# A change to a kernel

A Trainium2 kernel in Tile. Each change is traced through the code before it is run; then its result is given, and at the end why.

## The inputs

From the reference program:

~~~python
D_MODEL = 1024
BATCH = 1
SEQ = 512
DEPTH = 2
GRID_W = 64
HEAD_DIM = 64
NA_HEADS = D_MODEL // 128
NA_WIDTH = NA_HEADS * HEAD_DIM
NA_KH_MAX = 8
NA_KW = 16
GQA_HEADS = D_MODEL // 128
GQA_KV_HEADS = max(1, GQA_HEADS // 4)
GQA_WIDTH = GQA_HEADS * HEAD_DIM
GQA_KV_WIDTH = GQA_KV_HEADS * HEAD_DIM
Q_BLOCK = 128
ROPE_THETA = 10000.0
ROPE_AXIS_DIM = HEAD_DIM // 2
SG_WIDTH = D_MODEL // 2
SG_GROUPS = SG_WIDTH // HEAD_DIM
SG_CHUNK = 128
N_BRANCH = 3
LN_EPS = 1e-5
RMS_EPS = 1e-6
DEEPNORM_ALPHA = (2.0 * DEPTH) ** 0.25
DEEPNORM_BETA = (8.0 * DEPTH) ** -0.25
IN_SPLITS = (NA_WIDTH, NA_WIDTH, NA_WIDTH, NA_WIDTH,
             GQA_WIDTH, GQA_KV_WIDTH, GQA_KV_WIDTH, GQA_WIDTH,
             SG_WIDTH, SG_WIDTH, SG_WIDTH,
             N_BRANCH * D_MODEL)
IN_WIDTH = 4 * NA_WIDTH + 2 * GQA_WIDTH + 2 * GQA_KV_WIDTH + 3 * SG_WIDTH + N_BRANCH * D_MODEL
N_GROUPS = 4
GROUP = D_MODEL // N_GROUPS
CHUNK = 64
HGRN_HEADS = 4
GLA_HEADS = 4
RWKV_HEADS = 4
def setup_inputs(seed=0):
    out = dict(first_inputs(seed))
    for name, value in second_inputs(seed + 1).items():
        if name != "x":
            out[name + "_2"] = value
    return out
def setup_inputs(seed=0):
    import zlib
    import numpy as np
    out = dict(_drawn_inputs(seed))
    spreads = {}
    factors = {'b_in': 4.33,
     'na_rpb': 8.0,
     'q_norm_g': 8.0,
     'k_norm_g': 8.0,
     'sg_ln_g': 8.0,
     'sg_ln_b': 8.0,
     'sg_b': 8.0,
     'w_br_b': 2.959,
     'ln1_g_2': 3.01,
     'ln1_b_2': 3.04,
     'ln2_g_2': 3.436,
     'ln2_b_2': 3.371,
     'hgrn_lb_logits_2': 4.635,
     'hgrn_norm_g_2': 8.0,
     'gla_gate_w2_2': 3.397,
     'gla_gate_b_2': 6.887,
     'gla_norm_g_2': 8.0,
     'rwkv_w2_2': 7.446,
     'rwkv_a0_2': 6.412,
     'rwkv_k_k_2': 8.0,
     'rwkv_k_a_2': 8.0,
     'rwkv_r_k_2': 8.0,
     'rwkv_lnx_g_2': 8.0,
     'rwkv_lnx_b_2': 8.0,
     'rwkv_v0_2': 8.0,
     'rwkv_v1_2': 3.709,
     'rwkv_v2_2': 3.435}
    for name, (base, spread) in spreads.items():
        noise = np.random.default_rng([zlib.crc32(name.encode()), seed]).standard_normal(out[name].shape)
        drawn = base * np.exp(spread * noise) if base else spread * noise
        out[name] = jnp.asarray(drawn.astype(out[name].dtype))
    for name, factor in factors.items():
        out[name] = (out[name] * factor).astype(out[name].dtype)
    return out
~~~

## The kernel

This version passes the check below. Parts that the changes do not touch are left out, as marked.

~~~python
from contextlib import ExitStack, nullcontext
from itertools import chain
from types import SimpleNamespace
import numpy as np
import concourse.bass as bass
import concourse.tile as tile
from concourse import mybir
F32 = mybir.dt.float32
F32R = mybir.dt.float32r
I32 = mybir.dt.int32
U32 = mybir.dt.uint32
AF = mybir.ActivationFunctionType
ALU = mybir.AluOpType
AX = mybir.AxisListType
PSUM = bass.MemoryType.PSUM
P = 128
D = 1024
S = 512
KT = D // P
# ... lines 20 to 23 left out
CW = 256
N_C = 47
W_N = 1024
W_BUFS = 4
# ... lines 28 to 33 left out
V = 1.2
PC = (9.6, 8, 4)
RW = 58
PF, PS = (0, 1), (0,)
EA = {2: (0,), 4: (1,)}
AV = (1,)
WA = (38, 73)
WB = (64, 172)
# ... lines 42 to 54 stand in the diff
NA_K0 = (0, 0, 1, 2)
NA_K1 = (2, 3, 4, 4)
def _pack(w, width):
    k, n = w.shape
    kt = k // P
    nch = n // width
    return np.ascontiguousarray(
        w.reshape(kt, P, nch, width).transpose(2, 1, 0, 3).reshape(nch, P, kt * width))
def _cols(v):
    return np.ascontiguousarray(v.reshape(-1, P).T)
def _na_index():
    t = np.arange(S)
    col, row = t // 8, t % 8
    start = np.clip(col - 8, 0, 48)
    idx = np.zeros((P, 896), np.int64)
    for a, off in ((1, 0), (0, 384), (3, 640)):
# ... lines 71 to 73 left out
        co = np.clip(col[None, k] - col[q, None] + 15, 0, 30)
        ok = (col[None, k] >= start[q, None]) & (col[None, k] < start[q, None] + 16)
        idx[:, off:off + len(k)] = np.where(ok, ro * 31 + co, 15 * 31)
    return idx
def _rope_tables():
    t = np.arange(S)
    row = (t // 64).astype(np.float32)
    col = (t % 64).astype(np.float32)
    e = -np.arange(0, 32, 2, dtype=np.float32) / np.float32(32)
    fr = (np.float32(10000.0) ** e).astype(np.float32)
    ang = np.concatenate([row[:, None] * fr, col[:, None] * fr], -1).astype(np.float64)
# ... lines 85 to 90 left out
def _consts():
    ident = np.eye(P, dtype=np.float32)
# ... lines 93 to 97 left out
    return np.ascontiguousarray(np.concatenate([ident, swap, blk, c, s], 1))
GQ_HEADS = [0, 4, 1, 5, 2, 6, 3, 7]
def _gq(cols):
    return np.concatenate([cols[..., h * 64:(h + 1) * 64] for h in GQ_HEADS], -1)
def _in_order(w):
    g = lambda a, b: w[..., a:b]
    gates = w[..., 4864:]
    return np.concatenate(
# ... lines 106 to 110 left out
def host_arrays(inp):
    a = {}
    a["x"] = inp["x"].reshape(S, D)
# ... lines 114 to 118 left out
    for l in range(DEPTH):
        a[f"w1_{l}"] = _pack(_in_order(inp["w_in"][l]), CW)
        br = inp["w_br_b"][l]
        brb = np.concatenate([br[h * 64:(h + 1) * 64] for h in GQ_HEADS], 0)
        for i, w in enumerate((inp["w_br_a"][l], inp["w_br_c"][l], brb)):
            a[f"wbr_{l}_{i}"] = _pack(w, 512)
        a[f"wo1_{l}"] = _pack(inp["w_out"][l], CW)
        pad = np.concatenate(
# ... lines 127 to 133 left out
        rows += [inp["ln_post_g"][l], inp["ln_post_b"][l], inp["b_out"][l],
                 b[C_SGU * P:(C_SGV + 4) * P],
                 np.concatenate([inp["sg_ln_g"][l], inp["sg_ln_b"][l]])]
# ... lines 137 to 140 left out
    vec += [np.concatenate([_cols(lbl[l]) for l in range(DEPTH)], 1), _invf()]
    for l in range(DEPTH):
        a[f"w2_{l}"], a[f"w2m_{l}"], a[f"w2t_{l}"] = _in2(inp["w_in_2"][l])
        a[f"wo2_{l}"] = _pack(inp["w_out_2"][l].reshape(KT, P, D)[list(Y_ORDER)].reshape(D, D), 512)
        mu = inp["rwkv_mu_2"][l]
        v0 = inp["rwkv_v0_2"][l - 1] if l else np.zeros(256, np.float32)
        vec += [_cols(mu[:1024]), np.concatenate([mu[1024:].reshape(32, 1), z(96)])]
# ... lines 148 to 161 left out
    gate_up = lambda g, u: np.concatenate(
        [w for m in range(11) for w in (g[:, m * P:(m + 1) * P], u[:, m * P:(m + 1) * P])], 1)
    fg, fu, fd = (inp[f"ffn_w_{n}_2"][0] for n in ("gate", "up", "down"))
    for i in range(2):
        cs = slice(1408 * i, 1408 * (i + 1))
        a[f"fgu_{i}"] = _pack(gate_up(fg[:, cs], fu[:, cs]), CW)
# ... lines 168 to 176 stand in the diff
    a["rows"] = np.ascontiguousarray(np.stack(rows))
    return a
def _invf():
    half = np.arange(32, dtype=np.float32)
    f = (np.float32(10000.0) ** (-half / np.float32(32))).astype(np.float32)
    return np.tile(f, 4).reshape(P, 1)
def _in2(w):
    g = lambda a, n: w[:, a:a + n]
    feat = np.concatenate(
# ... lines 186 to 188 left out
    misc = np.concatenate([g(2832, 32), g(1536, 16)], 1)
    tok = np.concatenate([g(512, 256), g(1280, 256), g(3376, 256)], 1)
    return _pack(feat, CW), _pack(misc, 48)[0], _pack(tok, CW)
# ... lines 192 to 194 left out
Y_ORDER = (0, 1, 4, 5, 2, 3, 6, 7)
LEVELS = (1, 2, 4, 8, 16, 32, 64)
def _consts2():
# ... lines 198 to 212 left out
    before = (i[:, None] < i[None]).astype(np.float64)
    f = np.concatenate([perm, blk, cen, strict, incl, reset, sign, sign] + ret + [before], 1)
    f = f.astype(np.float32)
    m = [_level(1)] + [_level(s).T for s in LEVELS]
    return np.ascontiguousarray(f), np.ascontiguousarray(np.concatenate(m, 1).astype(np.float32))
# ... lines 218 to 224 left out
V2 = {"mu": 0, "w0": 9, "a0": 11, "kk": 13, "ka": 15, "rk": 17, "lxg": 19, "lxb": 21, "v0": 23, "hng": 25,
      "gng": 26, "ggb": 27}
R2_L = R_L + 5 * DEPTH
T_R, T_K, T_V, T_WA, T_G, T_HF, T_HQ, T_LQ, T_LK, T_LR, T_HG, T_RQ, T_RK, T_RG = (
    0, 2, 4, 6, 7, 8, 10, 12, 13, 14, 16, 18, 20, 22)
def weave(*streams):
    live = [[g, float(total), 0.0] for g, total in streams]
    while live:
        s = min(live, key=lambda x: x[2] / x[1])
        try:
            s[2] += next(s[0])
        except StopIteration:
            live.remove(s)
class Ahead:
    def __init__(self):
        self.todo = []
    def __call__(self, f, *args):
        self.todo.append([lambda: f(*args)])
        if len(self.todo) > LAG:
            self.first()
    def also(self, f):
        self.todo[-1].append(f)
    def first(self):
        for f in self.todo.pop(0):
            f()
    def flush(self):
        while self.todo:
            self.first()
class K:
    def __init__(self, ctx, tc, aps):
        self.tc, self.nc, self.aps = tc, tc.nc, aps
# ... lines 256 to 261 left out
        self.dp = pool("dp", bufs=1, space=bass.MemoryType.DRAM)
        nc = self.nc
        x = [[lambda t=t, j=j: self.load(aps["x"][t * P:(t + 1) * P, j * S:(j + 1) * S], "H") for j in range(2)]
             for t in range(4)]
        self.H = [[f() for f in y] for y in x[:2]]
        self.norm_begin(0, 1)
        self.H += [[f() for f in y] for y in x[2:]]
        cst = self.cp.tile([P, 384], F32, name="cst")
        nc.sync.dma_start(cst, aps["cst"][:, :384])
        self.ident, self.swap, self.blk = cst[:, 0:128], cst[:, 128:256], cst[:, 256:384]
# ... lines 272 to 282 left out
        self.hd = [self.dp.tile([S, S], F32, name=f"hd{j}") for j in range(2)]
    def act(self, out, src, f, **kw):
        if f == AF.Ln and not self.log_exp:
            with self.tc.issue_after(self.last_act):
                self.nc.scalar.preload_act_table_set("natural_log_exp_and_others")
        if f in (AF.Ln, AF.Tanh, AF.Silu, AF.Sin):
            self.log_exp = f == AF.Ln
        i = self.nc.scalar.activation(out, src, f, **kw)
        self.last_act = i.ins
        return i
    def bank(self, tag, bufs=2):
        return self.ps.tile([P, 512], F32, name=tag, tag=tag, bufs=bufs)
    def c(self, name="c", dt=F32):
        return self.xp.tile([P, S], dt, name=name, tag="C", bufs=N_C)
    def cs(self, n, name="c", dt=F32):
        return [self.c(name, dt) for _ in range(n)]
    def load(self, src, name="ld"):
        t = self.c(name)
        n = src.shape[1]
        self.nc.sync.dma_start(t[:, :n], src)
        return t
    def row(self, i):
        src = self.aps["rows"]
        out = []
        for h in range(2):
            t = self.c("row")
            self.nc.sync.dma_start(t, bass.AP(tensor=src.tensor, offset=src.offset + i * D + h * S, ap=[[0, P], [1, S]]))
            out.append(t)
        return out
    def weights(self, src, kt, width):
        nc = self.nc
        out = []
        per = max(1, W_N // width)
        for k0 in range(0, kt, per):
            n = min(per, kt - k0) * width
            raw = self.wp.tile([P, W_N], F32, name="wr", tag="wr", bufs=W_RAW)
            hi = self.wp.tile([P, W_N], F32R, name="wh", tag="wh", bufs=W_BUFS)
            lo = self.wp.tile([P, W_N], F32R, name="wl", tag="wl", bufs=W_BUFS)
            nc.sync.dma_start(raw[:, :n], src[:, k0 * width:k0 * width + n])
            nc.scalar.copy(hi[:, :n], raw[:, :n])
            ins, free, held = self.behind
            self.behind = (ins, free - 1, held - (free <= 0))
            with self.tc.issue_after(ins) if free <= 0 < held else nullcontext():
                nc.vector.tensor_sub(lo[:, :n], raw[:, :n], hi[:, :n].bitcast(F32))
            for c in range(0, n, width):
                out.append((hi[:, c:c + width], lo[:, c:c + width]))
        return out
    def mm3(self, out, lh, ll, rh, rl, first, last):
        mm = self.nc.tensor.matmul
        mm(out, lh, rh, start=first, stop=False)
        mm(out, lh, rl, start=False, stop=False)
        mm(out, ll, rh, start=False, stop=last)
    def split(self, hi, lo, src, scale=None):
        nc = self.nc
        if scale is None:
            nc.scalar.copy(hi, src)
            return nc.vector.tensor_sub(lo, src, hi.bitcast(F32))
        else:
            nc.scalar.mul(hi, src, scale)
            nc.vector.scalar_tensor_tensor(lo, src, scale, hi.bitcast(F32), op0=ALU.mult, op1=ALU.subtract)
    def proj_f(self, w, c0, hT, kt=KT):
# ... lines 344 to 359 left out
    def norm_begin(self, ng, nb, bo=None, keep=None, spill=False, tags="tsatsamt", pool=()):
        banks = [{"t": "tp", "s": "sc", "a": "av", "m": "mm"}[c] for c in tags]
        self.ln = SimpleNamespace(g=self.row(ng), b=self.row(nb), bo=None if bo is None else self.row(bo),
                                  keep=keep, spill=spill, tags=banks, tp={}, pool=pool, late=None,
# ... lines 364 to 366 left out
    def norm_rows(self, t, st, apply=True):
        nc, ln, H = self.nc, self.ln, self.H
# ... lines 369 to 376 left out
    def norm_apply(self, t):
        nc, ln, H = self.nc, self.ln, self.H
# ... lines 379 to 387 left out
        ln.late = t
        if t == 3:
            self.norm_late()
    def norm_late(self):
        nc, ln, H = self.nc, self.ln, self.H
        t, ln.late = ln.late, None
# ... lines 394 to 400 left out
    def norm_transpose(self, t, ks=range(7)):
# ... lines 402 to 407 left out
    def norm_end(self):
        nc, ln, H = self.nc, self.ln, self.H
# ... lines 410 to 439 left out
        nc, aps = self.nc, self.aps
# ... lines 441 to 453 left out
    def tmp(self, name="tmp"):
        return self.xp.tile([P, S], F32, name=name, tag="tmp", bufs=TMPB)
# ... lines 456 to 464 left out
        self.act(s, src, AF.Exp, scale=-1.0, bias=mn[:, j:j + 1], accum_out=sm[:, j:j + 1])
    def hybrid(self, l, hT):
        nc, aps = self.nc, self.aps
# ... lines 468 to 494 left out
        def both(x):
# ... lines 496 to 501 left out
        def twice(x):
            hi, lo = self.cs(2, "kh", F32R), self.c("kl", F32R)
# ... lines 504 to 509 left out
        def na_attention():
            ahead = Ahead()
            nxt = both(nq[0]), *twice(nk[0])
            for i in range(4):
                av = self.bank("av")
                qs, kh, kl = nxt
                for u in range(2):
# ... lines 517 to 524 left out
                    for a in range(4):
                        k0, k1 = NA_K0[a] * P, NA_K1[a] * P
# ... lines 527 to 646 left out
        mg = []
        def branch(n, y, zc):
# ... lines 649 to 657 left out
            for m in range(KT):
# ... lines 659 to 661 left out
                if m % 4 == 0:
                    wb = self.weights(aps[f"wbr_{l}_{n}"][m // 4], 4, 512)
                o = self.proj_f(wg, (m % 2) * P, hT)
                yield BY[1]
                g = self.tmp()
                self.act(g, o, AF.Tanh, scale=0.5, bias=hbcol(gc))
                pb = self.bank("mm")
                for kk in range(4):
                    cs = slice((m % 4) * P, (m % 4) * P + P)
                    self.mm3(pb, wb[kk][0][:, cs], wb[kk][1][:, cs], yh[kk], yl[kk], kk == 0, kk == 3)
                if n == 0:
                    nc.vector.scalar_tensor_tensor(mg[m], g, 1.0, pb, op0=ALU.add, op1=ALU.mult)
                else:
                    nc.vector.scalar_tensor_tensor(g, g, 1.0, pb, op0=ALU.add, op1=ALU.mult)
                    nc.vector.tensor_add(mg[m], mg[m], g)
# ... lines 677 to 679 left out
        for _ in branch(2, yb, C_GQZ):
            pass
        mT = (xp.tile([P, KT, S], F32R, name="mh", tag="hh"), xp.tile([P, KT, S], F32R, name="ml", tag="hl"))
        for m in range(KT):
            self.split(mT[0][:, m, :], mT[1][:, m, :], mg[m], 0.5)
# ... lines 685 to 687 left out
        for js in ((0,), (1,), (2, 3)):
            w = [self.weights(aps[f"wo1_{l}"][j], KT, CW) for j in js]
            for t in range(4):
                for j, wj in zip(js, w):
                    self.add_resid(st, t, j, self.proj_t(wj, CW, t, mT))
# ... lines 693 to 695 left out
    def av_step(self, av, r, a, pt, sm, nb, v):
# ... lines 697 to 700 left out
        tp = self.bank("tp")
        for b in range(nb):
            nc.tensor.transpose(tp[:, b * P:(b + 1) * P], pt[:, b * P:(b + 1) * P], self.ident)
        pT = self.tmp()
        if a in AV:
            nc.scalar.copy(pT[:, :n], tp[:, :n])
# ... lines 707 to 710 left out
    def second_block(self, hT):
        nc, aps = self.nc, self.aps
# ... lines 713 to 719 left out
        for c0 in range(0, 8 * P, S):
            nc.gpsimd.tensor_copy(msk[:, c0:c0 + S], self.load(aps["msk2"][:, c0:c0 + S]))
# ... lines 722 to 724 left out
        for h in (slice(0, 64), slice(64, P)):
            nc.gpsimd.tensor_copy(m64[h], msk[h, :7 * P].rearrange("p (n c) -> p n c", c=P)[:, :, h])
            nc.gpsimd.tensor_copy(self.ident64[h], self.ident[h, h])
# ... lines 728 to 730 left out
        for name, val in (("m_rms", RMS_EPS), ("m_ln", LN_EPS), ("m_lnx", 64e-5), ("one", 1.0),
                          ("b15", 15 * float(np.log(2.0)))):
# ... lines 733 to 758 left out
    def rotary_tables(self):
        nc, aps = self.nc, self.aps
        src = aps["pos"]
        pi = self.c("posi", I32)
        nc.sync.dma_start(pi, bass.AP(tensor=src.tensor, offset=src.offset, ap=[[0, P], [1, S]]))
# ... lines 764 to 769 left out
        for period in (two_pi * 4096.0, two_pi, two_pi):
            parts, rest = [], period
            for _ in range(4):
                m, e = np.frexp(rest)
                p = float(np.ldexp(np.round(m * 2 ** 7), int(e) - 7))
                parts.append(p)
                rest -= p
            nc.vector.tensor_scalar(n, ang, float(1.0 / period), magic, op0=ALU.mult, op1=ALU.add)
# ... lines 778 to 782 left out
        half = float(np.pi / 2)
# ... lines 784 to 804 left out
        nc.vector.tensor_scalar(b, lb, -0.5, 0.5, op0=ALU.mult, op1=ALU.add)
        nc.vector.tensor_add(a, lb, b)
        self.lb_a, self.lb_b = a, b
        self.lb_nb = self.cp.tile([P, 2], F32, name="lb_nb")
        nc.vector.tensor_scalar(self.lb_nb, b, -1.0, None, op0=ALU.mult)
    def moe_begin(self):
# ... lines 811 to 817 stand in the diff
        nc.vector.tensor_copy(self.rw[:, :, 0:8], rv)
        nc.vector.tensor_sub(self.rw[:, :, 8:16], rv, self.rw[:, :, 0:8].bitcast(F32))
        self.fold = self.cp.tile([16, 8], F32, name="fold")
        nc.vector.tensor_add(self.fold, self.ident[:16, 0:8], self.ident[:16, 8:16])
        raw = self.load(self.aps["cst2"][:, 1154 + 4 * S:1154 + 4 * S + P], "bfraw")[:, :P]
        self.before = self.cp.tile([P, 2, P], F32R, name="before")
        nc.vector.tensor_copy(self.before[:, 0], raw)
        nc.vector.tensor_copy(self.before[:, 1], self.ones)
        f = dict(base=0, allow_small_or_imprecise_dtypes=True)
        self.io = self.cp.tile([P, P], F32, name="io")
        nc.gpsimd.iota(self.io, pattern=[[1, P]], channel_multiplier=0, **f)
        self.tok = self.cp.tile([P, 2, 4], F32, name="tok")
        for c in range(2):
# ... lines 831 to 838 stand in the diff
        lp = self.bank("sc")
        for k in range(KT):
            for i, h in enumerate(hT):
                nc.tensor.matmul(lp[:16], self.rw[:, k, :], h[:, k, :], start=k + i == 0, stop=k + i == KT)
        ls = self.tmp()
        nc.scalar.copy(ls[:16], lp[:16])
# ... lines 845 to 849 left out
        m8, i8 = new("rtm", [4, 8]), new("rti", [4, 8], U32)
# ... lines 851 to 853 left out
        ef = new("rtef", [8])
        nc.vector.tensor_copy(ef.rearrange("p (c t) -> p t c", c=2), i8[:, :, 0:2])
        oh, mk = new("rtoh", [8, 8]), new("rtmk", [4, 8], F32R)
        each = lambda x, n: x.unsqueeze(1).to_broadcast([P, 8, n])
        own = lambda x, n: x.unsqueeze(2).to_broadcast([P, 8, n])
        nc.vector.tensor_tensor(oh, each(self.io[:, 0:8], 8), own(ef, 8), op=ALU.is_equal)
# ... lines 860 to 862 left out
        mm = nc.tensor.matmul
# ... lines 864 to 867 left out
        mm(cp_[:, :32], self.before[:, 1], mf, start=True, stop=True)
        def pick(name, val):
            x, o = self.tmp()[:, :64].rearrange("p (c e) -> p c e", e=8), new(name, [8, 1])
            for c in range(2):
                nc.vector.tensor_mul(x[:, 4 * c:4 * c + 4], oh[:, 4 * c:4 * c + 4], val)
            nc.vector.tensor_reduce(o, x, axis=AX.X, op=ALU.add)
# ... lines 874 to 893 stand in the diff
        nc.vector.tensor_mul(at, x, own(self.tok.rearrange("p c t -> p (c t)"), n))
        wp = self.bank("sc")
# ... lines 896 to 902 stand in the diff
        self.act(z, z, AF.Exp)
        nc.vector.tensor_reduce(a, z, axis=AX.X, op=ALU.add)
        nc.vector.reciprocal(a, a)
        nc.vector.tensor_mul(z, z, a.to_broadcast([P, 4, 8]))
        nc.vector.tensor_add(a, z[:, :, 0:1], z[:, :, 1:2])
        nc.vector.reciprocal(a, a)
        for c in range(2):
            nc.vector.tensor_mul(g[:, c, :].unsqueeze(2), z[:, :, c:c + 1], a)
        pos = new("rtpos", [2, 4])
        pf = pos.rearrange("p c t -> p (c t)")
        stt(pf, ct, float(P), pt, op0=ALU.mult, op1=ALU.add)
        stt(pf, rd, float(SLOTS), pf, op0=ALU.mult, op1=ALU.add)
        tot, most, mi = new("rtc", [8, 1]), new("rtmost", [1]), new("rtmi", [1], I32)
        nc.vector.tensor_reduce(tot, cp_[:, :32].rearrange("p (t e) -> p e t", e=8), axis=AX.X, op=ALU.add)
        nc.vector.tensor_reduce(most, tot.rearrange("p e o -> p (e o)"), axis=AX.X, op=ALU.max)
        nc.vector.tensor_copy(mi, most)
        return who, pos, g, mi
    def moe(self, hT, norm):
        nc, aps = self.nc, self.aps
        who, pos, g, mi = self.route(hT)
        before = self.combine(0, CUT, pos, g)
        run = [self.expert(e, 0, who, self.c, iter(()) if e < 7 else before) for e in range(8)]
        next(run[0])
        next(run[0])
        rv = nc.values_load(mi[0:1, 0:1], min_val=0, max_val=S)
        for e in range(8):
            if e == 7:
                self.norm_begin(*norm, keep=[aps["out_0_dram"][0][:, j * S:(j + 1) * S] for j in range(2)], pool=PF)
                last = self.choose(pos, g)
            next(run[e])
            if e < 7:
                next(run[e + 1])
            next(run[e])
            if e < 7:
                next(run[e + 1])
            next(run[e], None)
        for _ in before:
            pass
# ... lines 941 to 947 stand in the diff
                        n = seen[name] = seen.get(name, -1) + 1
                        if (name, n) not in held:
                            held[name, n] = self.c(name, dt)
                        return held[name, n]
                    for _ in self.expert(e, r, who, tile, iter(())):
                        pass
                for _ in self.combine(r * SLOTS, SLOTS, pos, g):
                    pass
        st = self.xp.tile([P, 4, 2, 6], F32, name="st2", tag="st2", bufs=2)
        for t in range(4):
            ts = slice(t * P, (t + 1) * P)
            for j in range(2):
                h = self.H[t][j]
                ps = self.bank(("tp", "mm")[j])
                self.mm(ps, last[0][:, ts], own[0][j], True, False)
                self.mm(ps, last[1][:CAP - P, ts], own[1][j][:CAP - P], False, True)
# ... lines 964 to 966 left out
    def choose(self, pos, g):
        nc = self.nc
        at, gr = self.slots(CUT, CAP, pos, g, True)
        n = CAP - P
        am = self.xp.tile([P, 4], F32, name="am", tag="am")
        nc.vector.tensor_scalar(am, at, float(n), None, op0=ALU.subtract)
        out = []
        for col, w in ((am, P), (at, n)):
            x, y = self.c("sel"), self.c("selT")
            tp = self.bank("tp")
            for t in range(4):
                z = x[:, t * w:(t + 1) * w]
                nc.vector.tensor_scalar(z, self.io[:, :w], col[:, t:t + 1], gr[:, t:t + 1], op0=ALU.is_equal, op1=ALU.mult)
                nc.tensor.transpose(tp[:w, t * P:(t + 1) * P], z, self.ident)
            nc.scalar.copy(y[:w], tp[:w])
            out.append(y)
        return out
    def slots(self, lo, n, pos, g, one=False):
        nc, new = self.nc, lambda n, dt=F32: self.xp.tile([P, 2, 4], dt, name=n, tag=n, bufs=4)
        x, y, gr, at = new("cbx"), new("cby"), new("cbg"), new("cbi", I32)
        nc.vector.tensor_scalar(x, pos, float(lo), None, op0=ALU.is_ge)
        nc.vector.scalar_tensor_tensor(x, pos, float(lo + n), x, op0=ALU.is_lt, op1=ALU.mult)
        nc.vector.tensor_mul(gr, g, x)
        nc.vector.scalar_tensor_tensor(y, pos, -float(lo), x, op0=ALU.add, op1=ALU.mult)
# ... lines 991 to 996 left out
    def wide(self, i):
        tag, n = (("wr", W_RAW), ("wl", W_BUFS))[i]
        return self.wp.tile([P, D], F32, name="yrow", tag=tag, bufs=n)
    def gather(self, out, src, at):
        self.nc.gpsimd.indirect_dma_start(out=out, out_offset=None, in_=src,
                                          in_offset=bass.IndirectOffsetOnAxis(ap=at, axis=0))
    def combine(self, lo, n, pos, g):
        nc = self.nc
        at, gr = self.slots(lo, n, pos, g)
        for t in range(4):
            for c in range(2):
                i = at[:, c, t:t + 1]
                if lo:
                    w = self.wide(c)
                    self.gather(w, self.yd[lo // SLOTS - 1], i)
                    y = [w[:, :S], w[:, S:]]
                else:
                    y = self.cs(2, "yrow")
                    for j in range(2):
                        self.gather(y[j], self.ya[j], i)
                for j in range(2):
                    h = self.H[t][j]
                    nc.vector.scalar_tensor_tensor(h, y[j], gr[:, c, t:t + 1], h, op0=ALU.mult, op1=ALU.add)
# ... lines 1020 to 1127 stand in the diff
        for m in range(11):
            w = self.weights(wgu[m], KT, CW)
            g = self.proj_f(w, 0, hT)
            s = self.tmp()
            self.act(s, g, AF.Silu)
            u = self.proj_f(w, P, hT)
            nc.vector.tensor_mul(s, s, u)
            ah.append(self.c("ah", F32R))
            al.append(self.c("al", F32R))
            self.split(ah[m], al[m], s)
# ... lines 1138 to 1141 left out
        order = [[(j, k0, kn)] for j in range(2) for k0, kn in ((0, 3), (3, 4))] + [[(0, 7, 4), (1, 7, 4)]]
        for part in order:
            w = [self.weights(wd[j][:, k0 * 512:(k0 + kn) * 512], kn, 512) for j, k0, kn in part]
            for t in range(4):
                for (j, k0, kn), wj in zip(part, w):
                    if k0 == 0:
                        acc[j, t] = self.bank((("mm", "mm", "sc", "sc"), ("av", "av", "tp", "tp"))[j][t])
                    for k in range(kn):
                        ts = slice(t * P, t * P + P)
                        self.mm3(acc[j, t], ah[k0 + k][:, ts], al[k0 + k][:, ts], *wj[k],
                                 k0 + k == 0, k0 + k == 10)
                    if k0 == 7:
                        h = self.H[t][j]
# ... lines 1155 to 1161 left out
    def mixers(self, l, hT):
        nc, aps = self.nc, self.aps
# ... lines 1164 to 1169 left out
        def feat(t):
            if t % 2 == 0:
                hold["w"] = self.weights(wf[t // 2], KT, CW)
            return self.proj_f(hold["w"], (t % 2) * P, hT)
        def tok(i, out):
            w = self.weights(aps[f"w2t_{l}"][i], KT, CW)
            v = self.cs(2, "vt")
            for t in range(4):
                o = self.proj_t(w, CW, t, hT)
                nc.scalar.copy(v[t // 2][:, (t % 2) * CW:(t % 2) * CW + CW], o)
                yield 2.6
            out.append(lambda t, c0, n: v[t // 2][:, (t % 2) * CW + c0:(t % 2) * CW + c0 + n])
# ... lines 1182 to 1187 left out
        wm = self.weights(aps[f"w2m_{l}"], KT, 48)
        ms = self.bank("mm")
        for kk in range(KT):
            self.mm3(ms[:48], *wm[kk], hT[0][:, kk, :], hT[1][:, kk, :], kk == 0, kk == KT - 1)
        g2 = self.shift(ms, mu(8), 32)
        nc.scalar.copy(g2[32:48, :], ms[32:48, :])
        z = self.rwkv_common(v, wa, g1, g2)
        G, Kk, Q, hg, V, lq, lg = [], [], [], [], [], [], []
        def hgrn_projection():
            for i in range(2):
                g, kk = self.forget(feat(T_HF + i), i)
                G.append(g)
                Kk.append(kk)
                yield 5.2
            for i in range(2):
                x = feat(T_HQ + i)
                t, xh = self.tmp(), self.c("lq")
# ... lines 1205 to 1207 left out
                Q.append(xh)
                yield 5.2
            yield from tok(0, V)
            for i in range(2):
                hg.append(self.gate_silu(feat(T_HG + i)))
                yield 5.2
        def gla_projection():
            lq.extend(self.cs(2, "lq"))
            nc.scalar.mul(lq[0], feat(T_LQ), float(32.0 ** -0.5))
            yield 5.2
            nc.scalar.copy(lq[1], feat(T_LK))
            yield 5.2
            yield from tok(1, V)
            for i in range(2):
                lg.append(self.gate_silu(feat(T_LR + i)))
# ... lines 1223 to 1226 left out
        def out_projection():
            self.H = [[self.load(self.hd[j][t * P:(t + 1) * P, :], "H") for j in range(2)] for t in range(4)]
            yh, yl = self.xp.tile([P, KT, S], F32R, name="yh", tag="hh"), self.xp.tile([P, KT, S], F32R, name="yl", tag="hl")
            st = self.xp.tile([P, 4, 2, 6], F32, name="st2", tag="st2", bufs=2)
            nb = R2_L + 4 * l
            self.norm_begin(nb, nb + 1, keep=self.xnd if l == 1 else None)
            for half in range(2):
                if half:
                    yield -1
                for n in range(4):
                    kk = 4 * half + n
                    src, sc = self.y[Y_ORDER[kk]]
                    self.split(yh[:, kk, :], yl[:, kk, :], src, sc)
                for js in ((0, 1),) if half else ((0,), (1,)):
                    w = [self.weights(aps[f"wo2_{l}"][j][:, half * 2048:(half + 1) * 2048], 4, 512) for j in js]
                    for t in range(4):
                        ts = slice(t * P, (t + 1) * P)
                        for j, wj in zip(js, w):
                            o = self.bank("mm")
                            for n in range(4):
                                self.mm3(o, yh[:, 4 * half + n, ts], yl[:, 4 * half + n, ts], *wj[n],
                                         n == 0, n == 3)
                            nc.vector.tensor_add(self.H[t][j], o, self.H[t][j])
                            if half:
                                nc.vector.bn_stats(st[:, t, j, :], self.H[t][j])
# ... lines 1252 to 1255 left out
        R = lambda i: self.rwkv_pair(i, r, k, v, wa, g1, z)
        outp = out_projection()
        ph1 = iter(lambda: next(outp), -1)
        retp = self.ret_projection(rt, feat, tok)
        H = lambda i: self.linear_core(Q[i], Kk[i], G[i], 2, [(V[0], 2 * i)], [hg[i]], "hng", i)
        def pause():
            yield LAG_R
        late = lambda f: (yield from f())
        rcore = late(lambda: self.ret_core(rt))
        weave((R(0), RW), (chain(pause(), R(1)), RW), (chain(hgrn_projection(), gla_projection()), WC))
        weave((H(0), WD[0]), (H(1), WD[1]), (retp, WD[2]))
        weave((gla(), WE[0]), (rcore, WE[1]), (ph1, WE[2]))
        for _ in outp:
            pass
        return self.norm_end()
    def forget(self, x, i):
        nc = self.nc
        g, kk, t = self.c("lf"), self.c("lk"), self.tmp()
# ... lines 1274 to 1306 left out
    def mm(self, out, lhsT, rhs, start=True, stop=True):
        self.nc.tensor.matmul(out, lhsT, rhs, start=start, stop=stop)
# ... lines 1309 to 1333 left out
    def rwkv_pair(self, i, r, k, v, wa, g1, s2z):
# ... lines 1335 to 1338 left out
        cs = slice(i * P, i * P + P)
# ... lines 1340 to 1377 left out
        nc.vector.scalar_tensor_tensor(bon, r, self.v2("rk", i), k, op0=ALU.mult, op1=ALU.mult)
# ... lines 1379 to 1406 left out
        copy = (nc.scalar.copy, nc.vector.tensor_copy, nc.gpsimd.tensor_copy)
# ... lines 1408 to 1463 left out
        tv = tok(v, "vT")
        yield 0.5
        tp = v4(tokens(at))
# ... lines 1467 to 1494 left out
        G = self.cs(2, "G")
# ... lines 1496 to 1549 left out
    def emit_y(self, m, src, scale=None):
# ... lines 1551 to 1575 left out
    def linear_core(self, Q, Kk, Pf, nh, V, gs, gname, m0):
        nc = self.nc
        kd = P // nh
        X = self.c("lx")
# ... lines 1580 to 1587 left out
        dp = self.bank("sc")
# ... lines 1589 to 1682 left out
        for n, t0, sc in (("q", T_RQ, 1.0), ("k", T_RK, 0.125)):
# ... lines 1684 to 1729 left out
def kernel(**inputs):
# ... lines 1731 to 1734 left out
    aps = {}
    for name, a in arrays.items():
        aps[name] = nc.dram_tensor(name, a.shape, mybir.dt.from_np(a.dtype), kind="ExternalInput").ap()
    aps["out_0_dram"] = nc.dram_tensor("out_0_dram", (1, S, D), F32, kind="ExternalOutput").ap()
# ... lines 1739 to 1742 left out
~~~

## The check

Each version is built for the chip and then run in the instruction-level simulator with its race detector on. The run must end, and the outputs must be finite and agree with the reference within bounds. A version can fail by a data race, a semaphore race, a deadlock, NaN or inf, wrong values, a read of memory that it has not written, or a refusal by the build. The simulator fills memory that was never written with NaN and refuses most reads of bytes that still belong to an earlier tile. Tile gives a tile its slot at its first write; tiles of one tag take their slots in the order in which the code first writes them, while other ready work may be reordered; a deadlock over slots is found when the kernel is built.

## Change 1, to the kernel above

~~~diff
--- before.py
+++ after.py
@@ -42,13 +42,16 @@
 WC = 73
 WD = (28, 19.6, 39.9)
 WE = (30, 20, 31)
-BS = (0, 1, 1, 2, 1, 1)
+BS = (2, 4, 6, 7, 9, 10)
 SY, IY, YE, TE = 0.92, (0.5, 0.35, 0.5), (0, 1), (0, 1)
 LAG_R = 4
 NY, GY, GP = 1.2, 2.0, 5.2
 BY = (5.2, 5.2, 2.6)
-CAP = 192
+CAP = 160
 GROUP = 2
+REST = CAP - P
+PER = P // REST
+ROUNDS = -(-S // CAP)
 SLOTS = 8 * CAP
 LISTS = SLOTS // P
 CUT = SLOTS - CAP
@@ -168,9 +171,7 @@
         a[f"fd_{i}"] = _pack(fd[cs], 512)
     mg, mu_, md = (inp[f"moe_w_{n}_2"][0] for n in ("gate", "up", "down"))
     for e in range(8):
-        gu = [w[e][:, c * 256:(c + 1) * 256] for c in range(6) for w in (mg, mu_)]
-        a[f"mgu_{e}"] = _pack(np.concatenate(gu[:10], 1), 512)
-        a[f"mgv_{e}"] = _pack(np.concatenate(gu[10:], 1), 256)
+        a[f"mgu_{e}"] = _pack(gate_up(mg[e], mu_[e]), CW)
         a[f"md_{e}"] = _pack(md[e], D)[0]
     a["router"] = np.ascontiguousarray(inp["moe_router_2"][0].reshape(KT, P, 8).transpose(1, 0, 2).reshape(P, KT * 8))
     a["vec"] = np.ascontiguousarray(np.concatenate(vec, 1))
@@ -811,7 +812,7 @@
         nc = self.nc
         self.xnd = [self.dp.tile([S, S], F32, name=f"xnd{j}") for j in range(2)]
         self.ya = [self.dp.tile([CUT, S], F32, name=f"ya{j}") for j in range(2)]
-        self.yd = [self.dp.tile([SLOTS, D], F32, name=f"yd{r}") for r in range(2)]
+        self.yd = [self.dp.tile([SLOTS, D], F32, name=f"yd{r}") for r in range(ROUNDS - 1)]
         raw = self.load(self.aps["router"], "rraw")[:, :KT * 8]
         self.rw = self.cp.tile([P, KT, 16], F32R, name="rw")
         rv = raw.rearrange("p (k e) -> p k e", e=8)
@@ -831,8 +832,8 @@
             nc.gpsimd.iota(self.tok[:, c], pattern=[[P, 4]], channel_multiplier=1, **f)
         self.rest = self.cp.tile([P, 2, 8], F32, name="rest")
         for e in range(8):
-            nc.gpsimd.memset(self.rest[:, 0, e:e + 1], float(64 * (e % 2) - P))
-            nc.gpsimd.memset(self.rest[:, 1, e:e + 1], float(7 + e // 2 - (e if e < 7 else 11)))
+            nc.gpsimd.memset(self.rest[:, 0, e:e + 1], float(REST * (e % PER) - P))
+            nc.gpsimd.memset(self.rest[:, 1, e:e + 1], float(7 + e // PER - (e if e < 7 else LISTS - 1)))
     def route(self, hT):
         nc, cp = self.nc, self.cp
         new = lambda name, shape, dt=F32: cp.tile([P] + shape, dt, name=name)
@@ -874,20 +875,21 @@
             return o.rearrange("p c o -> p (c o)")
         dp, dc = (pick(f"rtd{i}", self.rest[:, i].unsqueeze(1).to_broadcast([P, 4, 8])) for i in range(2))
         col = new("rtcol", [8])
-        nc.vector.tensor_scalar(col, ef, 7.0, 4.0, op0=ALU.is_ge, op1=ALU.mult)
+        nc.vector.tensor_scalar(col, ef, 7.0, float(LISTS - 8), op0=ALU.is_ge, op1=ALU.mult)
         nc.vector.tensor_add(col, col, ef)
         rk = pick("rtrk", te(rp[:, :32]))
         rd, pt, ct, cc = (new(n, [8]) for n in ("rtrd", "rtpt", "rtct", "rtcc"))
         stt = nc.vector.scalar_tensor_tensor
         nc.vector.tensor_scalar(rd, rk, float(CAP), None, op0=ALU.is_ge)
-        stt(rd, rk, 2.0 * CAP, rd, op0=ALU.is_ge, op1=ALU.add)
+        for i in range(2, ROUNDS):
+            stt(rd, rk, float(i * CAP), rd, op0=ALU.is_ge, op1=ALU.add)
         stt(rk, rd, -float(CAP), rk, op0=ALU.mult, op1=ALU.add)
         stt(pt, rk, float(P), dp, op0=ALU.is_ge, op1=ALU.mult)
         nc.vector.tensor_add(pt, pt, rk)
         stt(ct, rk, float(P), dc, op0=ALU.is_ge, op1=ALU.mult)
         nc.vector.tensor_add(ct, ct, col)
         stt(cc, rd, float(LISTS), ct, op0=ALU.mult, op1=ALU.add)
-        n = 3 * LISTS
+        n = ROUNDS * LISTS
         at, x = (y[:, :8 * n].rearrange("p (i n) -> p i n", n=n) for y in (self.c("rtat", F32R), self.tmp()))
         hot = [y.rearrange("p (i n) -> p i n", n=P) for y in self.cs(2, "rthot", F32R)]
         nc.vector.tensor_tensor(x, each(self.io[:, 0:n], n), own(cc, n), op=ALU.is_equal)
@@ -896,7 +898,7 @@
         for i in range(8):
             nc.vector.tensor_scalar(hot[i // 4][:, i % 4], self.io, pt[:, i:i + 1], None, op0=ALU.is_equal)
             mm(wp[:, :n], hot[i // 4][:, i % 4], at[:, i], start=i == 0, stop=i == 7)
-        who = new("rtwho", [3, LISTS], I32)
+        who = new("rtwho", [ROUNDS, LISTS], I32)
         nc.vector.tensor_copy(who.rearrange("p r s -> p (r s)"), wp[:, :n])
         z, a, g = new("rtz", [4, 8]), new("rta", [4, 1]), new("rtg", [2, 4])
         nc.vector.tensor_sub(z, m8, m8[:, :, 0:1].to_broadcast([P, 4, 8]))
@@ -941,7 +943,7 @@
         own = self.last
         with self.tc.If(rv > CAP):
             held = {}
-            for r in (1, 2):
+            for r in range(1, ROUNDS):
                 for e in range(8):
                     seen = {}
                     def tile(name, dt=F32):
@@ -1020,108 +1022,92 @@
                 yield
     def expert(self, e, rnd, who, tile, beside):
         nc, aps = self.nc, self.aps
-        H = CAP - P
-        first, rest, both = slice(0, P), slice(P, CAP), slice(P, 2 * P)
-        lo_rest, lo = slice(CAP, 2 * P), slice(2 * P, 2 * CAP)
-        def low(x, f):
-            nc.vector.tensor_sub(x[:, :, lo_rest], f[:, :, rest], x[:, :, rest].bitcast(F32))
-            nc.vector.tensor_sub(x[:, :, lo], f[:, :, first], x[:, :, first].bitcast(F32))
-        main, rest_col = e if e < 7 else 11, 7 + e // 2
+        R = REST
+        main, rest_col = e if e < 7 else LISTS - 1, 7 + e // PER
+        own = R * (e % PER)
         X = [tile("xg") for _ in range(2)]
-        if e % 2 == 0:
-            self.late = [tile("xl") for _ in range(2)]
+        late = [tile("xl") for _ in range(2)] if e % PER == 0 else None
         for j in range(2):
             self.gather(X[j], self.xnd[j], who[:, rnd, main:main + 1])
-            if e % 2 == 0:
-                self.gather(self.late[j], self.xnd[j], who[:, rnd, rest_col:rest_col + 1])
-        own = slice(H * (e % 2), H * (e % 2) + H)
+        if late:
+            for j in range(2):
+                self.gather(late[j], self.xnd[j], who[:, rnd, rest_col:rest_col + 1])
         x = self.xp.tile([P, KT, S], F32R, name="xgT", tag=("hh", "hl")[e % 2])
-        for k in range(0, KT, 2):
+        def turned(src):
             tp = self.bank("tp")
-            f = tp[:, :2 * CAP].rearrange("p (k n) -> p k n", n=CAP)
-            for i in range(2):
-                kk = k + i
-                c0 = i * CAP
-                cs = slice((kk % 4) * P, (kk % 4 + 1) * P)
-                nc.tensor.transpose(tp[:, c0:c0 + P], X[kk // 4][:, cs], self.ident)
-                nc.tensor.transpose(tp[:, c0 + P:c0 + CAP], self.late[kk // 4][own, cs], self.ident[own, own])
-            nc.scalar.copy(x[:, k:k + 2, :CAP], f)
-            low(x[:, k:k + 2], f)
+            for k in range(4):
+                nc.tensor.transpose(tp[:, k * P:(k + 1) * P], src[:, k * P:(k + 1) * P], self.ident)
+            return tp
+        def put_in(ks, c0, n, f):
+            hi = x[:, ks, c0:c0 + n]
+            nc.scalar.copy(hi, f)
+            nc.vector.tensor_sub(x[:, ks, CAP + c0:CAP + c0 + n], f, hi.bitcast(F32))
+        halves = [slice(0, 4), slice(4, 8)]
+        for j in range(2):
+            put_in(halves[j], 0, P, turned(X[j]).rearrange("p (k n) -> p k n", n=P))
+        if late:
+            self.xr = [tile("xr") for _ in range(2)]
+            for j in range(2):
+                nc.scalar.copy(self.xr[j], turned(late[j]))
+        for j in range(2):
+            put_in(halves[j], P, R, self.xr[j].rearrange("p (k e r) -> p k e r", e=PER, r=R)[:, :, e % PER])
         yield
-        def products(o, n, lhs, rhs, k0=0, k1=None):
-            k1 = n if k1 is None else k1
-            for g0 in range(k0, k1, GROUP):
-                ks = range(g0, min(g0 + GROUP, k1))
-                for k in ks:
-                    for i, w in enumerate(rhs(k)):
-                        self.mm3(o[0][i], lhs(k)[:, first], lhs(k)[:, lo], *w, k == 0, k == n - 1)
-                for k in ks:
-                    for i, w in enumerate(rhs(k)):
-                        for m in range(2):
-                            nc.tensor.matmul(o[1][i], lhs(k)[:, both], w[m],
-                                             start=k == 0 and m == 0, stop=k == n - 1 and m == 1)
-        def late_sum(o, n, t=None):
-            t = self.tmp("late") if t is None else t
-            nc.scalar.copy(t[:H, :n], o[H:, :n])
-            nc.vector.tensor_add(t[:H, :n], o[:H, :n], t[:H, :n])
-            return t
+        mm = nc.tensor.matmul
         aa = []
-        def hidden(act, nm):
-            tp = self.bank("tp")
-            tv = tp[:, :nm * CAP].rearrange("p (m n) -> p m n", n=CAP)
-            for i in range(nm):
-                nc.tensor.transpose(tv[:, i, first], act[:, i * P:(i + 1) * P], self.ident)
-                nc.tensor.transpose(tv[:, i, rest], act[:H, 256 + i * P:256 + (i + 1) * P], self.ident[:H, :H])
-            for i in range(nm):
-                x = tile("aa", F32R)[:, :2 * CAP]
-                nc.scalar.copy(x[:, :CAP], tv[:, i])
-                low(x.unsqueeze(1), tv[:, i:i + 1])
-                aa.append(x)
-        acts = []
-        for c in range(6):
-            n = 256 if c < 5 else 128
-            g, b = self.bank("mm")[:, :2 * n], self.bank("sc")[:, :2 * n]
-            w = self.weights(aps[f"mgu_{e}"][c] if c < 5 else aps[f"mgv_{e}"][0], KT, 2 * n)
-            products(([g], [b]), KT, lambda k: x[:, k], lambda k: [w[k]])
-            act = tile("act")
+        for m in range(11):
+            w = self.weights(aps[f"mgu_{e}"][m], KT, CW)
+            o = self.bank("mm"), self.bank("sc")
+            for k in range(KT):
+                for i in range(2):
+                    wh, wl = (z[:, i * P:(i + 1) * P] for z in w[k])
+                    mm(o[i][:, :2 * CAP], wh, x[:, k, :2 * CAP], start=k == 0, stop=False)
+                    mm(o[i][:, :256], wl, x[:, k, :256], start=False, stop=k == KT - 1)
             s = self.tmp()
-            self.act(s[:, :n], g[:, :n], AF.Silu)
-            nc.vector.tensor_mul(act[:, :n], s[:, :n], g[:, n:])
-            t = late_sum(b, 2 * n)
-            self.act(s[:H, 256:256 + n], t[:H, :n], AF.Silu)
-            nc.vector.tensor_mul(act[:H, 256:256 + n], s[:H, 256:256 + n], t[:H, n:2 * n])
-            if 0 < c < 5:
-                hidden(acts[-1], 2)
-            acts.append(act)
-            for _ in range(BS[c]):
+            g, u = s[:, :CAP], s[:, CAP:2 * CAP]
+            for y, z in ((g, o[0]), (u, o[1])):
+                nc.vector.tensor_reduce(y.unsqueeze(2), z[:, :2 * CAP].rearrange("p (z n) -> p n z", z=2),
+                                        axis=AX.X, op=ALU.add)
+            self.act(g, g, AF.Silu)
+            nc.gpsimd.tensor_mul(g, g, u)
+            y = tile("aa", F32R)[:, :2 * CAP]
+            self.split(y[:, :CAP], y[:, CAP:], g)
+            aa.append(y)
+            if m in BS:
                 next(beside, None)
-            if c in (0, 2, 5):
+            if m in (1, 5, 10):
                 yield
         o = [self.bank(t) for t in ("mm", "sc", "av", "av")]
         w = self.weights(aps[f"md_{e}"], 11, D)
-        down = (o[:2], o[2:]), 11, lambda k: aa[k], lambda k: [tuple(z[:, i * S:(i + 1) * S] for z in w[k]) for i in range(2)]
-        products(*down, 0, 4)
-        hidden(acts[4], 2)
-        hidden(acts[5], 1)
-        next(beside, None)
-        products(*down, 4, 8)
-        next(beside, None)
-        products(*down, 8)
+        for g0 in range(0, 11, GROUP):
+            ks = range(g0, min(g0 + GROUP, 11))
+            for k in ks:
+                hi, lo = aa[k][:, :P], aa[k][:, CAP:CAP + P]
+                for i in range(2):
+                    c = slice(i * S, (i + 1) * S)
+                    self.mm3(o[i], hi, lo, w[k][0][:, c], w[k][1][:, c], k == 0, k == 10)
+            for k in ks:
+                rest = aa[k].rearrange("p (z n) -> p z n", z=2)[:, :, P:]
+                for i in range(2):
+                    for z in range(2):
+                        mm(o[2 + i][:2 * R], rest, w[k][z][:, i * S:(i + 1) * S], start=k + z == 0, stop=k + z == 11)
+            if g0 in (2, 6):
+                next(beside, None)
         def put(row, n, j, y):
             dst = self.yd[rnd - 1][row:row + n, j * S:(j + 1) * S] if rnd else self.ya[j][row:row + n]
             nc.sync.dma_start(dst, y)
         keep = e == 7 and rnd == 0
         self.last = [], []
         for j in range(2):
-            y = tile("ey")
+            y, t = tile("ey"), tile("el")
             nc.scalar.copy(y, o[j])
-            t = late_sum(o[2 + j], S, tile("el") if keep else None)
+            nc.scalar.copy(t[:R], o[2 + j][R:2 * R])
+            nc.vector.tensor_add(t[:R], o[2 + j][:R], t[:R])
             if keep:
                 self.last[0].append(y)
                 self.last[1].append(t)
             else:
                 put(main * P, P, j, y)
-                put(rest_col * P + own.start, H, j, t[:H])
+                put(rest_col * P + own, R, j, t[:R])
     def swiglu(self, hT, wgu, wd, norm):
         nc = self.nc
         ah, al = [], []
~~~

### Trace

1. Hunks, in order.
   - Constants: `BS` becomes positions in m, `CAP` 192→160, and `REST`, `PER`, `ROUNDS` are new.
   - Host: `mgu_e` is packed as interleaved gate/up at width 256, and `mgv_e` goes.
   - `moe_begin`: the number of `yd` DRAM tiles, and the `rest` offsets.
   - `route`: `col`, `rd`, `n`, `who`.
   - `moe`: rounds 1 to ROUNDS-1 inside `If`.
   - `expert`: rewritten. It touches tags C (`xg`, `xl`, `xr`, `aa`, `ey`, `el`), hh/hl, tmp, wr/wh/wl and the banks tp, mm, sc, av.

2. Constants. `REST` = 32, `PER` = 4, `ROUNDS` = -(-512//160) = 4, `SLOTS` = 1280, `LISTS` = 10, `CUT` = 1120. Four rounds cover 640 ≥ 512 tokens. Main lists are 0..6 and 9; rest lists are 7 (experts 0-3) and 8 (experts 4-7). Expert 7's rest starts at 8·128 + 96 = 1120, which is `CUT`, and its main runs 1152..1279. So `[CUT, SLOTS)` is exactly expert 7, as `slots(CUT, CAP, ...)` needs.

3. Host packing. `gate_up` makes 11 pairs of 128 columns from a 1408-wide matrix, 2816 in all, and `_pack(..., CW)` gives 11 chunks of [P, 2048]. `aps[f"mgu_{e}"][m]` for m = 0..10 is in range. `weights(..., KT, CW)` makes two 1024-wide tiles per call. Is `mgv_e` still read? Its only printed reader was the removed `c < 5` expression.

4. Routing. For rank 140 in expert 5, `dp` = 32·1-128 = -96, so `pt` = 44, partition 32 + 12. `dc` = 7+1-5 = 3, so `ct` = 8. For expert 7, `col` = 7+2 = 9, and its `dc` = 8-9 = -1 gives list 8. `rd` counts thresholds 160, 320 and 480. `n` = 40, so `y[:, :8 * n]` is 320 of 512 columns, and `self.io[:, 0:n]` has 128. `wp[:, :40]` fits `who` [4, 10]. Unused slots sum to token 0, a valid gather row.

5. DRAM bounds and coverage. In round 0, experts 0..6 put mains in rows 0..895, list 7 in 896..1023, and the rests of 4, 5, 6 in 1024..1119. All 1120 rows of `ya` are written, the last ending at its bound. In later rounds all eight experts write all 1280 rows of `yd[rnd - 1]`; rounds 1..3 use indices 0..2 of three tiles, and `combine` reads `lo // SLOTS - 1` = 0..2.

6. Transposes into x. `turned(X[j])` fills a whole tp bank with four 128-column blocks. `put_in(halves[j], 0, P, ...)` writes hi columns 0..127 and lo 160..287. The rest call writes hi 128..159 and lo 288..319. Together 0..319 is complete for all eight k. In the main call the vector subtraction takes one PSUM input and one SBUF input, which the Trainium skill's PSUM page allows; its bank read follows the scalar copy because it reads `hi`.

7. Does `self.xr` hold the right expert when read? Column k·128 + p of a turned bank is slot p, and `(k e r)` with r = 32 gives slot 32e + r. Experts 1..3 read what expert 0 wrote. Expert 4 replaces it at its first `next`, in loop e = 3. Every read of `self.xr` precedes the first yield of its expert, so expert 3 has already read.

8. Gate/up matmuls. `mm(o[i][:, :2 * CAP], wh, x[:, k, :2 * CAP], start=k == 0, ...)` writes 320 columns, below one bank. The second matmul covers `:256`, always after the first, so its bits are set and it adds. It takes in 96 lo columns as well: those get wl·xlo, a genuine term of the full product, so no error arises. No matmul with `stop` writes columns 256..319; on the chip, as the PSUM page says, `last_mm` acts like 0x0, so the data stand there. gate and up use different banks (mm and sc), so neither `start` clears the other.

9. Activation. The reduce views 320 columns as [160, 2], adding column n and 160+n, into fp32 SBUF [160, 1]. One PSUM input, fp32 output. `nc.gpsimd.tensor_mul(g, g, u)` has three SBUF operands in a tmp tile, legal for GpSimd. `split` then fills `aa` 0..159 and 160..319. No transposition is needed, since the stationary operand is the weight and the output already has hidden units on partitions.

10. Down product. `hi` is 0..127 and `lo` 160..287. `rest` is [P, 2, 32]: a stationary operand of 64 columns with one later step of 160 elements within the partition, which is in order for the memory. Whether the builder takes a two-dimensional free pattern for a stationary operand is not printed; the SBUF page describes operands as dim 0 plus element steps, so nothing in the hardware forbids it. Output `[:2 * R]` is 64 rows. `start` holds at k = 0, z = 0 and `stop` at k = 10, z = 1 (sum 11); k = 9 reaches 10 at most and k = 10, z = 0 gives 10, so the flags fall once each.

11. Late sum. `nc.scalar.copy(t[:R], o[2 + j][R:2 * R])` moves partitions 32..63 to 0..31, starting on a quadrant. The add has one PSUM input and writes t in place. Rows 0..31 are hi and 32..63 lo of the same slots, so the sum is right.

12. Final use for expert 7. `last[1][:CAP - P, ts]` and `own[1][j][:CAP - P]` use 32 rows, all written by `y[:w]` with w = 32 and by `t[:R]`. `choose` subtracts 32 for the main list, matching step 2.

13. Does `beside` run too early? The combine reads `ya`, so expert 6 must be emitted first. Expert 7's first two `next` calls cover m = 0, 1 and fall before expert 6 ends; `BS` begins at 2, so no combine step is taken there. Calls then number 6, plus g0 = 2 and 6, giving 8: the four t by two c steps.

14. C slots, 47. In round 0 around the handover: H 8, xg 2, xl 2, xr 2, `aa` 11+2, ey/el 4, about 31; expert 7 adds four norm rows, up to four selection tiles and the `yrow` tiles of the combine, some after others are released. In `If`, held is 2+2+2+11+2+2 = 21 against the former 2+2+6+11+2 = 23, beside H 8, last 4, selection 2 and rows 4: about 39. Tiles held by left-out lines are not visible, but the held set shrinks. `tmp` loses a use.

15. Banks and hh/hl. Expert e+1's x takes the other tag; expert e+2 writes it only after expert e's emission ends. Each m uses one mm and one sc bank, two deep; the down product takes mm, sc and two av. The eleven `md` tiles over four buffers are consumed in k order, two k at a time.

16. Weighing. Index maps, coverage and flags all close. The riskiest new access is `rest`, the two-run stationary operand, closed by `aa[k].rearrange("p (z n) -> p z n", z=2)[:, :, P:]` staying inside one partition row with both runs written by `split`. Remaining doubt is builder acceptance of that operand. Forecast: the version passes.

Verdict before the run: it passes the check (chance of passing: 82 in 100).

### Result

The version was refused by the build.

~~~text
AssertionError: matmul: the stationary operand (lhsT) lowers to [[512, 128], [160, 2], [1, 32]], which must be a [K, M] pattern with exactly one free dimension (got 3 dims including the partition dim); slice or rearrange lhsT so its free dims merge (the compiler back end: "RHS AP can only have one free dimension")
  line 1715, in build: kb.second_block(kb.first_block())
  line 759, in second_block: self.moe(hT, (nb + 2, nb + 3))
  line 940, in moe: next(run[e], None)
  line 1092, in expert: mm(o[2 + i][:2 * R], rest, w[k][z][:, i * S:(i + 1) * S], start=k + z == 0, stop=k + z == 11)
~~~

## Trying a fix

Step 10 left open whether the builder takes `rest`; the message answers it: `[160, 2], [1, 32]` are two free dims. Its 32 high columns end at 160 and their low parts start at 288. This repair puts them side by side, so `split` gives way to ordered subtractions. No other printed stationary operand has two runs.

~~~diff
--- before.py
+++ after.py
@@ -1071,5 +1071,7 @@
             nc.gpsimd.tensor_mul(g, g, u)
             y = tile("aa", F32R)[:, :2 * CAP]
-            self.split(y[:, :CAP], y[:, CAP:], g)
+            nc.scalar.copy(y[:, :CAP], g)
+            nc.vector.tensor_sub(y[:, CAP:CAP + R], g[:, P:], y[:, P:CAP].bitcast(F32))
+            nc.vector.tensor_sub(y[:, CAP + R:], g[:, :P], y[:, :P].bitcast(F32))
             aa.append(y)
             if m in BS:
@@ -1082,10 +1084,10 @@
             ks = range(g0, min(g0 + GROUP, 11))
             for k in ks:
-                hi, lo = aa[k][:, :P], aa[k][:, CAP:CAP + P]
+                hi, lo = aa[k][:, :P], aa[k][:, CAP + R:]
                 for i in range(2):
                     c = slice(i * S, (i + 1) * S)
                     self.mm3(o[i], hi, lo, w[k][0][:, c], w[k][1][:, c], k == 0, k == 10)
             for k in ks:
-                rest = aa[k].rearrange("p (z n) -> p z n", z=2)[:, :, P:]
+                rest = aa[k][:, P:P + 2 * R]
                 for i in range(2):
                     for z in range(2):
~~~

`rest` becomes columns 128 to 191, one run of 64: high parts, then low parts, so output rows 0 to 31 and 32 to 63 keep their meaning. The main low part is columns 192 to 319, 128 wide. All 320 columns are written and no tile is added. The build stopped in expert 0, so the selection, the later rounds and slot pressure are still untested; these are the main risk, and a moderate one. Chance of passing: 83 in 100.

The patched version passed the check.

The run confirms the patch: with `rest` as one run of 64 columns the build finishes, and `choose` and slot use, which the refusal had kept from being tested, pass with it. The later rounds are built too, but they run only where `rv > CAP`, and the result does not show whether the simulated run entered them. The version was not run on a chip. It cures the fault and keeps the high and low late parts in one matmul for each `k`, output half and weight part. It gives up only the plain `split` order, at the cost of one more vector subtraction per `aa` tile.

## Why change 1 failed

The deciding rule comes from the build: without `perf_mode=DoubleRow`, a stationary operand may have exactly one free dimension after merging. The Trainium skill's SBUF page is more general, allowing an operand several element steps within the partition. Before the change `low` stored the late low part right after the late high part, so `both = slice(P, 2 * P)` was already one run.

On a chip. The build refuses this version, so no program exists and nothing reaches a chip.

The trace in hindsight. Step 10 went wrong. It formed the right pattern, "a stationary operand of 64 columns with one later step of 160 elements", named builder acceptance as open, and then leaned on the SBUF page, which "describes operands as dim 0 plus element steps". That page tells how the chip steps through an operand; the question was what the build accepts. Step 16 kept the doubt but closed the access by "staying inside one partition row", which answers a bounds question and not how many free dimensions the operand has.

The removed code pointed at the answer. `lo_rest, lo = slice(CAP, 2 * P), slice(2 * P, 2 * CAP)` put the late low part out of natural order, for which the contiguous `lhs(k)[:, both]` is the likely reason. The change replaced it with plain `split` order and a strided view, and no step asked what that placement had bought.

The layout counts of steps 2 and 4, the call count of step 13 and the held set of step 14 hold on recount, and the patched version, which leaves them alone, passes.

To carry over. When a change re-orders a buffer that feeds a matmul's stationary operand, write that operand out as [step, count] pairs and check that its free dimensions merge into one. A removed layout that looks out of order may have been what kept it one run.
